# A change to a kernel

A Trainium2 kernel in Tile for eight cores. Each change is traced through the code before it is run; then its result is given, and at the end why.

## The inputs

From the reference program:

~~~python
D_MODEL = 1024
BATCH = 1
SEQ = 1024
DEPTH = 1
CHUNK = 64
D_POOL = D_MODEL // 2
POOL_WINDOWS = (2, 4, 8, 16)
POOL_GROUPS = len(POOL_WINDOWS)
POOL_GC = D_POOL // POOL_GROUPS
D_MLSTM = D_MODEL // 2
N_HEADS = 4
HEAD_DIM = D_MLSTM // N_HEADS
CONV_K = 4
N_GROUPS = 4
EXPERTS_PER_GROUP = 8
N_EXPERTS = N_GROUPS * EXPERTS_PER_GROUP
TOP_K = 2
D_EXPERT = D_MODEL // 2
MOE_BLOCK = 128
EPS = 1e-6
SPLIT_SIZES = (D_POOL, D_MLSTM, D_MLSTM, D_MLSTM, D_MLSTM, N_HEADS, N_HEADS, D_MODEL, D_MODEL)
N_IN = sum(SPLIT_SIZES)
kernel_name = "hybrid_pool_mlstm_hmoe_block"
_drawn_inputs = setup_float32
def setup_float32(seed: int = 0) -> dict:
    key = jax.random.key(0)
    ks = jax.random.split(key, 24)
    nrm = jax.random.normal
    f32 = jnp.float32
    x = nrm(ks[0], (BATCH, SEQ, D_MODEL), f32)
    g_mix = 1.0 + 0.1 * nrm(ks[1], (DEPTH, D_MODEL), f32)
    w_in = nrm(ks[2], (DEPTH, D_MODEL, N_IN), f32) * D_MODEL ** -0.5
    b_i = 0.1 * nrm(ks[3], (DEPTH, N_HEADS), f32)
    b_f = jnp.linspace(3.0, 6.0, N_HEADS, dtype=f32)[None] + 0.1 * nrm(ks[4], (DEPTH, N_HEADS), f32)
    b_if = jnp.concatenate([b_i, b_f], axis=-1)
    conv_q = nrm(ks[5], (DEPTH, CONV_K, D_MLSTM), f32) * CONV_K ** -0.5
    conv_k = nrm(ks[6], (DEPTH, CONV_K, D_MLSTM), f32) * CONV_K ** -0.5
    g_head = 1.0 + 0.1 * nrm(ks[7], (DEPTH, D_MLSTM), f32)
    w_pool = nrm(ks[8], (DEPTH, POOL_GROUPS, POOL_GC, POOL_GC), f32) * POOL_GC ** -0.5
    pool_scale = 1.0 + 0.1 * nrm(ks[9], (DEPTH, D_POOL), f32)
    w_br_a = nrm(ks[10], (DEPTH, D_POOL, D_MODEL), f32) * D_POOL ** -0.5
    w_br_b = nrm(ks[11], (DEPTH, D_MLSTM, D_MODEL), f32) * D_MLSTM ** -0.5
    w_out = nrm(ks[12], (DEPTH, D_MODEL, D_MODEL), f32) * D_MODEL ** -0.5
    g_ffn = 1.0 + 0.1 * nrm(ks[13], (DEPTH, D_MODEL), f32)
    w_rg = nrm(ks[14], (DEPTH, D_MODEL, N_GROUPS), f32) * D_MODEL ** -0.5
    b_rg = 0.01 * nrm(ks[15], (DEPTH, N_GROUPS), f32)
    w_re = nrm(ks[16], (DEPTH, D_MODEL, N_EXPERTS), f32) * D_MODEL ** -0.5
    b_re = 0.01 * nrm(ks[17], (DEPTH, N_EXPERTS), f32)
    w_e_gate = nrm(ks[18], (DEPTH, N_EXPERTS, D_MODEL, D_EXPERT), f32) * D_MODEL ** -0.5
    w_e_up = nrm(ks[19], (DEPTH, N_EXPERTS, D_MODEL, D_EXPERT), f32) * D_MODEL ** -0.5
    w_e_down = nrm(ks[20], (DEPTH, N_EXPERTS, D_EXPERT, D_MODEL), f32) * D_EXPERT ** -0.5
    g_final = 1.0 + 0.1 * nrm(ks[21], (D_MODEL,), f32)
    return {"x": x, "g_mix": g_mix, "w_in": w_in, "b_if": b_if, "conv_q": conv_q,
            "conv_k": conv_k, "g_head": g_head, "w_pool": w_pool, "pool_scale": pool_scale,
            "w_br_a": w_br_a, "w_br_b": w_br_b, "w_out": w_out, "g_ffn": g_ffn,
            "w_rg": w_rg, "b_rg": b_rg, "w_re": w_re, "b_re": b_re, "w_e_gate": w_e_gate,
            "w_e_up": w_e_up, "w_e_down": w_e_down, "g_final": g_final}
def setup_float32(seed=0):
    import zlib
    import numpy as np
    out = dict(_drawn_inputs(seed))
    spreads = {}
    factors = {'b_rg': 42.114, 'b_re': 6.237}
    for name, (base, spread) in spreads.items():
        noise = np.random.default_rng([zlib.crc32(name.encode()), seed]).standard_normal(out[name].shape)
        drawn = base * np.exp(spread * noise) if base else spread * noise
        out[name] = __import__('jax').numpy.asarray(drawn.astype(out[name].dtype))
    for name, factor in factors.items():
        out[name] = (out[name] * factor).astype(out[name].dtype)
    return out
def setup_inputs():
    return {k: jnp.asarray(v).astype(jnp.bfloat16) for k, v in setup_float32(0).items()}
~~~

## The kernel

This version passes the check below. Parts that the changes do not touch are left out, as marked.

~~~python
import numpy as np
import ml_dtypes
import concourse.bass as bass
import concourse.tile as tile
from concourse import mybir
from concourse.kernels.custom_comms import mesh
BF = mybir.dt.bfloat16
F32 = mybir.dt.float32
I32 = mybir.dt.int32
U32 = mybir.dt.uint32
ALU = mybir.AluOpType
ACTF = mybir.ActivationFunctionType
AX = mybir.AxisListType
GROUPS = [list(range(8))]
NEG = -1.0e30
EPS = 1e-6
KSC = 128 ** -0.5
WINS = (2, 4, 8, 16)
def input_shard_spec():
    return {}
def _tables():
    p = np.arange(128)
    ident = np.eye(128, dtype=np.float32)
    su = (p[:, None] < p[None, :]).astype(np.float32)
    ones = np.ones((128, 128), np.float32)
    iota1 = np.broadcast_to(p[None, :] + 1.0, (128, 128)).astype(np.float32)
    maskneg = np.where(p[:, None] <= p[None, :], 0.0, NEG).astype(np.float32)
    rd = np.zeros((128, 8, 4, 5), np.float32)
    rd[..., 0] = p[:, None, None]
    rd[..., 1] = np.arange(8)[None, :, None]
    rd[..., 2] = 1.0
    cb = np.concatenate([ident, su, ones, iota1, maskneg, rd.reshape(128, 160)], axis=1)
    band = np.zeros((8, 128, 4, 128), np.float32)
    bandh = np.zeros((8, 16, 4, 128), np.float32)
    for c in range(8):
# ... lines 36 to 59 left out
    return (cb.astype(bf), band.reshape(8, 128, 512).astype(bf),
            bandh.reshape(8, 16, 512).astype(bf), pc, cf)
_DBG = None
def kernel(tc, ins, outs):
    nc = tc.nc
    out = outs[0]
    V, S, T, GP, SY = nc.vector, nc.scalar, nc.tensor, nc.gpsimd, nc.sync
# ... lines 67 to 72 left out
    def dbg(name, ap):
        if _DBG is not None and name in _DBG:
            d = nc.dram_tensor("dbg_" + name, list(ap.shape), ap.dtype)
            SY.dma_start(out=d[tuple(slice(None) for _ in ap.shape)], in_=ap)
    Hd = nc.dram_tensor("h_all", [1024, 1024], BF)
    Hm = nc.dram_tensor("h_mine", [128, 1024], BF)
    Yd = nc.dram_tensor("y_part", [1024, 1024], BF)
    pid = SY.partition_id()
    pidm = SY.snap((pid + 7) % 8, min_val=0, max_val=7)
    with (
# ... lines 83 to 87 left out
    ):
        def bank(shape, dt=F32):
            return ps.tile(shape, dt, tag="b", name="bk")
        xt = act.tile([128, 1024], BF, name="xt")
        xh = wk.tile([16, 1024], BF, tag="s2", bufs=6, name="xh")
        SY.dma_start(out=xt[:], in_=ins["x"][0, bass.ds(pid * 128, 128), :])
        SY.dma_start(out=xh[:], in_=ins["x"][0, bass.ds(pidm * 128 + 112, 16), :])
        cb = cst.tile([128, 800], BF, name="cb")
        S.dma_start(out=cb[:], in_=t_cb[:, :])
        ident, su, ones = cb[:, 0:128], cb[:, 128:256], cb[:, 256:384]
        iota1, maskneg = cb[:, 384:512], cb[:, 512:640]
        rd = cb[:, 640:800].rearrange("p (t g c) -> p t g c", t=8, g=4)
        rows = cst.tile([44, 128], BF, name="rows")
        S.dma_start(out=rows[0:16, :], in_=ins["conv_q"][0].rearrange("j (h c) -> (j h) c", c=128))
        S.dma_start(out=rows[16:32, :], in_=ins["conv_k"][0].rearrange("j (h c) -> (j h) c", c=128))
        S.dma_start(out=rows[32:40, :], in_=ins["g_mix"][0].rearrange("(k c) -> k c", c=128))
        S.dma_start(out=rows[40:44, :], in_=ins["pool_scale"][0].rearrange("(k c) -> k c", c=128))
        cf = cst.tile([128, 672], F32, name="cf")
        S.dma_start(out=cf[:], in_=t_cf[:, :])
        identf = cf[:, 0:128]
        sel = cf[0:4, 128:640].rearrange("p (h m) -> p h m", h=4)
        scan01 = cf[:, 640:672]
        pc = cst.tile([128, 20], F32, name="pc")
        SY.dma_start(out=pc[:], in_=t_pc[bass.ds(pid, 1), :, :].rearrange("a p c -> (a p) c"))
        wif = cst.tile([128, 8, 8], BF, name="wif")
        win = ins["w_in"][0].rearrange("(k p) n -> p k n", p=128)
        SY.dma_start(out=wif[:], in_=win[:, :, 2560:2568])
        bif = cst.tile([4, 2], BF, name="bif")
        S.dma_start(out=bif[:], in_=ins["b_if"][0].rearrange("(a h) -> h a", a=2))
        def wtile(src, eng=SY, n=512, k=8):
            t = wp.tile([128, k, n], BF, tag="w8", name="w8")
            eng.dma_start(out=t[:], in_=src)
            return t
        diag = act.tile([128, 32, 128], BF, tag="gd", name="diag")
# ... lines 122 to 125 left out
        band = cst.tile([128, 4, 128], BF, name="band")
        SY.dma_start(out=band[:], in_=t_band[bass.ds(pid, 1), :, :].rearrange("a p (g t) -> (a p) g t", g=4))
        bandh = cst.tile([16, 4, 128], BF, name="bandh")
        SY.dma_start(out=bandh[:], in_=t_bandh[bass.ds(pid, 1), :, :].rearrange("a p (g t) -> (a p) g t", g=4))
        wpool = cst.tile([128, 4, 128], BF, name="wpool")
        SY.dma_start(out=wpool[:], in_=ins["w_pool"][0].rearrange("g c d -> c g d"))
        wo = wtile(win[:, :, 2048:2560])
        ghB = cst.tile([128, 512], BF, name="ghB")
        SY.dma_start(out=ghB[:], in_=ins["g_head"][0:1, :].broadcast_to([128, 512]))
# ... lines 135 to 139 left out
        gfB = cst.tile([128, 1024], BF, name="gfB")
        SY.dma_start(out=gfB[:], in_=ins["g_ffn"][0:1, :].broadcast_to([128, 1024]))
        V.tensor_scalar(out=gfB[:], in0=gfB[:], scalar1=32.0, scalar2=None, op0=ALU.mult)
        gnB = cst.tile([128, 1024], BF, name="gnB")
        SY.dma_start(out=gnB[:], in_=ins["g_final"][:].unsqueeze(0).broadcast_to([128, 1024]))
        V.tensor_scalar(out=gnB[:], in0=gnB[:], scalar1=32.0, scalar2=None, op0=ALU.mult)
        brB = cst.tile([128, 36], BF, name="brB")
        SY.dma_start(out=brB[:, 0:4], in_=ins["b_rg"][0:1, :].broadcast_to([128, 4]))
        SY.dma_start(out=brB[:, 4:36], in_=ins["b_re"][0:1, :].broadcast_to([128, 32]))
        wr = cst.tile([128, 8, 36], BF, name="wr")
        SY.dma_start(out=wr[:, :, 0:4], in_=ins["w_rg"][0].rearrange("(k p) n -> p k n", p=128))
        SY.dma_start(out=wr[:, :, 4:36], in_=ins["w_re"][0].rearrange("(k p) n -> p k n", p=128))
        zt = wk.tile([128, 1024], BF, tag="s2", bufs=6, name="zt")
        GP.memset(zt[:], 0.0)
        for i in range(8):
            SY.dma_start(out=Yd[i * 128:(i + 1) * 128, :], in_=zt[:])
        weg = ins["w_e_gate"][0].rearrange("(g c) (k p) f -> c g p k f", c=8, p=128)
        weu = ins["w_e_up"][0].rearrange("(g c) (k p) f -> c g p k f", c=8, p=128)
        wed = ins["w_e_down"][0].rearrange("(g c) (k p) f -> c g p k f", c=8, p=128)
        ewt = []
        def load_expert(g):
            a = wtile(weg[bass.ds(pid, 1), g].rearrange("c p k f -> (c p) k f"))
            b = wtile(weu[bass.ds(pid, 1), g].rearrange("c p k f -> (c p) k f"))
            c = wtile(wed[bass.ds(pid, 1), g].rearrange("c p k f -> (c p) k f"), n=1024, k=4)
            ewt.append((a, b, c))
        colT = bank([128, 44], BF)
        T.transpose(colT[:], rows[:], ident[0:44, 0:44])
        col = cst.tile([128, 44], F32, name="col")
        V.tensor_copy(out=col[:], in_=colT[:])
# ... lines 169 to 171 left out
        sq = wk.tile([128, 1024], BF, tag="s2", bufs=6, name="sq")
        ss = act.tile([128, 2], F32, name="ss")
        S.activation(out=sq[:], in_=xt[:], func=ACTF.Square, accum_out=ss[:, 0:1])
        sqh = wk.tile([16, 1024], BF, tag="s2", bufs=6, name="sqh")
        S.activation(out=sqh[:], in_=xh[:], func=ACTF.Square, accum_out=ss[0:16, 1:2])
        rst = act.tile([128, 2], F32, name="rst")
        mh = cst.tile([128, 4], F32, name="mh")
        V.memset(mh[:], -0.5)
        def rstd_of(o, i):
            n = i.shape[0]
            V.tensor_scalar(out=o, in0=i, scalar1=1024.0 * EPS, scalar2=None, op0=ALU.add)
            GP.tensor_tensor(out=o, in0=o, in1=mh[0:n, 0:1], op=ALU.pow)
        rstd_of(rst[:, 0:1], ss[:, 0:1])
        rstd_of(rst[0:16, 1:2], ss[0:16, 1:2])
        hb = wk.tile([128, 1024], BF, tag="s2", bufs=6, name="hb")
        V.tensor_scalar(out=hb[:], in0=xt[:], scalar1=rst[:, 0:1], scalar2=32.0, op0=ALU.mult, op1=ALU.mult)
        hh = wk.tile([16, 1024], BF, tag="s2", bufs=6, name="hh")
        V.tensor_scalar(out=hh[:], in0=xh[:], scalar1=rst[0:16, 1:2], scalar2=pc[0:16, 0:1], op0=ALU.mult, op1=ALU.mult)
        hT = act.tile([128, 8, 144], BF, name="hT")
# ... lines 191 to 207 left out
        biff = act.tile([4, 2], F32, name="biff")
        V.tensor_copy(out=biff[:], in_=bif[:])
        G4 = wk.tile([4, 8, 128], F32, tag="f1024", name="G4")
        ig, fg, nf, lf, bc, aa, AA, nA = [G4[:, i, :] for i in range(8)]
        wl = nf
        V.tensor_scalar(out=fg, in0=gp_[:, 1, :], scalar1=biff[:, 1:2], scalar2=None, op0=ALU.add)
        V.tensor_scalar(out=ig, in0=gp_[:, 0, :], scalar1=biff[:, 0:1], scalar2=None, op0=ALU.add)
        V.scalar_tensor_tensor(out=nf, in0=fg, scalar=-1.0, in1=fg, op0=ALU.mult, op1=ALU.min)
        S.activation(out=nf, in_=nf, func=ACTF.Exp)
        S.activation(out=nf, in_=nf, func=ACTF.Ln, bias=1.0)
        V.scalar_tensor_tensor(out=lf, in0=fg, scalar=0.0, in1=nf, op0=ALU.min, op1=ALU.subtract)
        one4 = act.tile([4, 128], F32, name="one4")
        V.memset(one4[:], 1.0)
        V.tensor_tensor_scan(out=bc, data0=one4[:], data1=lf, initial=0.0, op0=ALU.mult, op1=ALU.add)
        V.tensor_tensor(out=aa, in0=ig, in1=bc, op=ALU.subtract)
        V.tensor_tensor_scan(out=AA, data0=aa, data1=aa, initial=NEG, op0=ALU.max, op1=ALU.max)
        V.tensor_scalar(out=nA, in0=AA, scalar1=-1.0, scalar2=None, op0=ALU.mult)
        st4 = act.tile([4, 4], F32, name="st4")
        V.tensor_copy(out=st4[:, 0:1], in_=bc[:, 127:128])
        V.tensor_tensor(out=st4[:, 1:2], in0=bc[:, 127:128], in1=AA[:, 127:128], op=ALU.add)
        V.tensor_scalar(out=st4[:, 2:3], in0=nA[:, 127:128], scalar1=float(np.log(KSC)), scalar2=None, op0=ALU.add)
        S.activation(out=wl, in_=aa, func=ACTF.Exp, bias=st4[:, 2:3])
# ... lines 230 to 232 left out
        cols = act.tile([128, 16], F32, name="cols")
        V.tensor_copy(out=cols[:], in_=cps[:])
# ... lines 235 to 238 left out
        E = act.tile([128, 4, 128], F32, name="E")
        for h in range(4):
            V.scalar_tensor_tensor(out=E[:, h, :], in0=nAb[:, h, :], scalar=a_c[:, h:h + 1], in1=maskneg, op0=ALU.add, op1=ALU.add)
        S.activation(out=E[:].rearrange("p h t -> p (h t)"), in_=E[:].rearrange("p h t -> p (h t)"), func=ACTF.Exp)
        d8 = act.tile([4, 8], F32, name="d8")
        V.tensor_scalar(out=d8[:, 0:4], in0=identf[0:4, 0:4], scalar1=st4[:, 0:1], scalar2=None, op0=ALU.mult)
        V.tensor_scalar(out=d8[:, 4:8], in0=identf[0:4, 0:4], scalar1=st4[:, 1:2], scalar2=None, op0=ALU.mult)
# ... lines 246 to 248 left out
        payf = act.tile([128, 266], F32, name="payf")
        pay = payf[:, 0:258].bitcast(BF)
        V.tensor_copy(out=payf[:, 258:266], in_=sps[:])
        qkT = []
        for qi, w in enumerate((wq, wk_)):
            zz = act.tile([128, 4, 144], BF, name=f"zz{qi}")
# ... lines 255 to 268 left out
            th = wk.tile([128, 512], F32, tag="th", name="th")
            S.activation(out=th[:], in_=cp[:].rearrange("p h t -> p (h t)"), func=ACTF.Tanh)
            qt = act.tile([128, 4, 128], BF, name=f"qT{qi}")
# ... lines 272 to 277 left out
        vx = act.tile([128, 4, 129], BF, name="vx")
        V.memset(vx[:, :, 128:129], 1.0)
        S.copy(out=vx[:, :, 0:128], in_=vp[:].rearrange("p (h e) -> p h e", h=4))
# ... lines 281 to 283 left out
        kw = act.tile([128, 4, 128], BF, name="kw")
# ... lines 285 to 295 left out
        gathf = act.tile([128, 8, 266], F32, tag="gd", name="gath")
        mesh.tile_mesh_allgather_device(tc, gathf[:], payf[:], "R p f -> S p R f", replica_groups=GROUPS)
        for g in range(2):
            load_expert(g)
# ... lines 300 to 302 left out
        st = act.tile([128, 4, 128], BF, name="st")
        V.scalar_tensor_tensor(out=st[:].rearrange("p h t -> p (h t)"), in0=sp[:].rearrange("p h t -> p (h t)"), scalar=KSC, in1=E[:].rearrange("p h t -> p (h t)"), op0=ALU.mult, op1=ALU.mult)
        loc = act.tile([128, 4, 129], F32, name="loc")
# ... lines 306 to 320 left out
        ub = act.tile([128, 512], BF, name="ub")
        S.copy(out=ub[:], in_=up[:])
        uhb = act.tile([16, 512], BF, name="uhb")
        S.copy(out=uhb[:], in_=uhp[:])
# ... lines 325 to 328 left out
        dT = act.tile([128, 4, 128], BF, name="dT")
        V.tensor_copy(out=dT[:], in_=dp[:])
# ... lines 331 to 333 left out
        ypT = act.tile([128, 4, 128], BF, name="ypT")
# ... lines 335 to 339 left out
        og = act.tile([128, 512], F32, name="og")
        S.activation(out=og[:], in_=op[:], func=ACTF.Tanh, scale=0.5)
        V.scalar_tensor_tensor(out=og[:], in0=og[:], scalar=1.0, in1=ghB[:], op0=ALU.add, op1=ALU.mult)
        tg = act.tile([128, 2, 1024], BF, name="tg")
# ... lines 344 to 349 left out
        ma = wk.tile([128, 1024], F32, tag="f1024", name="ma")
# ... lines 351 to 357 left out
        blm = act.tile([128, 4, 8], F32, name="blm")
        Bj = act.tile([128, 4, 8], F32, name="Bj")
        amj = act.tile([128, 4, 8], F32, name="amj")
        jm = pc[:, 1:9].unsqueeze(1).broadcast_to([128, 4, 8])
        jn = pc[:, 9:17].unsqueeze(1).broadcast_to([128, 4, 8])
        V.tensor_tensor(out=blm[:], in0=stg[:, :, 0:4].rearrange("p j h -> p h j"), in1=jm, op=ALU.mult)
        V.tensor_tensor(out=amj[:], in0=stg[:, :, 4:8].rearrange("p j h -> p h j"), in1=jn, op=ALU.add)
        V.tensor_tensor_scan(out=Bj[:].rearrange("p h j -> p (h j)"), data0=scan01, data1=blm[:].rearrange("p h j -> p (h j)"), initial=0.0, op0=ALU.mult, op1=ALU.add)
        V.tensor_tensor(out=amj[:], in0=amj[:], in1=Bj[:], op=ALU.subtract)
        mx = act.tile([128, 8], F32, name="mx")
        V.tensor_reduce(out=mx[:, 0:4], in_=amj[:], axis=AX.X, op=ALU.max)
        V.tensor_scalar(out=mx[:, 0:4], in0=mx[:, 0:4], scalar1=0.0, scalar2=None, op0=ALU.max)
        mp = act.tile([128, 4], F32, name="mp")
        V.tensor_tensor(out=mp[:], in0=mx[:, 0:4], in1=Bj[:, :, 7], op=ALU.add)
        V.tensor_tensor(out=amj[:], in0=amj[:], in1=mx[:, 0:4].unsqueeze(2).broadcast_to([128, 4, 8]), op=ALU.subtract)
        sj = act.tile([128, 4, 8], F32, name="sj")
        S.activation(out=sj[:].rearrange("p h j -> p (h j)"), in_=amj[:].rearrange("p h j -> p (h j)"), func=ACTF.Exp)
        sm = act.tile([128, 8, 4], F32, name="sm")
# ... lines 376 to 381 left out
        num = act.tile([128, 4, 129], F32, name="num")
        mv = act.tile([128, 4, 2], F32, name="mv")
        for hp in range(2):
            ips = [bank([128, 129]) for _ in range(2)]
            for j in range(2):
                h = hp * 2 + j
                for c in range(7):
                    sc = wk.tile([128, 129], BF, tag="sc", bufs=8, name="sc")
# ... lines 390 to 395 left out
                ti = wk.tile([128, 129], F32, tag="ti", name="ti")
                S.activation(out=ti[:], in_=ips[j][:], func=ACTF.Copy, scale=wi[:, h:h + 1])
                V.scalar_tensor_tensor(out=num[:, h, :], in0=loc[:, h, :], scalar=rl[:, h:h + 1], in1=ti[:], op0=ALU.mult, op1=ALU.add)
                bs = wk.tile([128, 6], F32, tag="bs", name="bs")
# ... lines 400 to 407 left out
        hm = act.tile([128, 512], BF, name="hm")
        for h in range(4):
            hn = wk.tile([128, 128], F32, tag="hn", name="hn")
            V.tensor_scalar(out=hn[:], in0=num[:, h, 0:128], scalar1=mv[:, h, 0:1], scalar2=rs_[:, h:h + 1], op0=ALU.subtract, op1=ALU.mult)
            V.tensor_tensor(out=hm[:, h * 128:(h + 1) * 128], in0=hn[:], in1=og[:, h * 128:(h + 1) * 128], op=ALU.mult)
        dbg("hm", hm[:])
# ... lines 414 to 416 left out
        hmT = act.tile([128, 4, 128], BF, name="hmT")
        V.tensor_copy(out=hmT[:, 0:2, :], in_=hmp[:, 0:2, :])
        S.copy(out=hmT[:, 2:4, :], in_=hmp[:, 2:4, :])
        mg = wk.tile([128, 1024], BF, tag="s2", bufs=6, name="mg")
        mT = wk.tile([128, 8, 128], BF, tag="s2", bufs=6, name="mT")
        for i in range(2):
# ... lines 423 to 426 left out
            mb = wk.tile([128, 512], F32, tag="th", name="mb")
# ... lines 428 to 433 left out
        x1 = act.tile([128, 1024], F32, name="x1")
        ss2 = act.tile([128, 4], F32, name="ss2")
        for i in range(2):
# ... lines 437 to 441 left out
            sq2 = wk.tile([128, 512], F32, tag="th", name="sq2")
            S.activation(out=sq2[:], in_=x1[:, sl], func=ACTF.Square, accum_out=ss2[:, i:i + 1])
        dbg("x1", x1[:])
        for g in range(2, 4):
            load_expert(g)
        V.tensor_tensor(out=ss2[:, 2:3], in0=ss2[:, 0:1], in1=ss2[:, 1:2], op=ALU.add)
        rstd_of(ss2[:, 3:4], ss2[:, 2:3])
        h2 = wk.tile([128, 1024], F32, tag="f1024", name="h2")
        hhi = wk.tile([128, 1024], BF, tag="s2", bufs=6, name="hhi")
        hlo = wk.tile([128, 1024], BF, tag="s2", bufs=6, name="hlo")
        V.scalar_tensor_tensor(out=h2[:], in0=x1[:], scalar=ss2[:, 3:4], in1=gfB[:], op0=ALU.mult, op1=ALU.mult)
        S.copy(out=hhi[:], in_=h2[:])
        V.tensor_tensor(out=hlo[:], in0=h2[:], in1=hhi[:], op=ALU.subtract)
        S.dma_start(out=Hm[:, :], in_=hhi[:])
        mesh.tile_mesh_allgather_device(tc, Hd[:, :], Hm[:, :], replica_groups=GROUPS, stream="h")
        h2T = []
        for src in (hhi, hlo):
            pt = bank([128, 8, 128], BF)
            for k in range(8):
                T.transpose(pt[:, k, :], src[:, k * 128:(k + 1) * 128], ident)
            d = wk.tile([128, 8, 128], BF, tag="s2", bufs=6, name="h2T" + str(len(h2T)))
            V.tensor_copy(out=d[:, 0:4, :], in_=pt[:, 0:4, :])
            S.copy(out=d[:, 4:8, :], in_=pt[:, 4:8, :])
            h2T.append(d)
        lg = bank([128, 36])
        for i in range(16):
            T.matmul(lg[:], lhsT=h2T[i // 8][:, i % 8, :], rhs=wr[:, i % 8, :], start=(i == 0), stop=(i == 15))
        L = act.tile([128, 36], F32, name="L")
        V.tensor_tensor(out=L[:], in0=lg[:], in1=brB[:], op=ALU.add)
        dbg("L", L[:])
        r_ = act.tile([128, 16], F32, name="r_")
        gmax, ngmax, Z, v1n, s2, zs, gw = [r_[:, i:i + 1] for i in range(7)]
        V.tensor_reduce(out=gmax, in_=L[:, 0:4], axis=AX.X, op=ALU.max)
        V.tensor_scalar(out=ngmax, in0=gmax, scalar1=-1.0, scalar2=None, op0=ALU.mult)
        ge = act.tile([128, 4], F32, name="ge")
        S.activation(out=ge[:], in_=L[:, 0:4], func=ACTF.Exp, bias=ngmax, accum_out=Z)
        gm = act.tile([128, 4], F32, name="gm")
        V.tensor_scalar(out=gm[:], in0=L[:, 0:4], scalar1=gmax, scalar2=NEG, op0=ALU.is_lt, op1=ALU.mult)
        el = act.tile([128, 4, 8], F32, name="el")
        V.tensor_tensor(out=el[:], in0=L[:, 4:36].rearrange("p (g e) -> p g e", g=4), in1=gm[:].unsqueeze(2).broadcast_to([128, 4, 8]), op=ALU.add)
        m8 = act.tile([128, 8], F32, name="m8")
# ... lines 483 to 485 left out
        ee = act.tile([128, 32], F32, name="ee")
        S.activation(out=ee[:], in_=elf, func=ACTF.Exp, bias=v1n)
        me = act.tile([128, 32], F32, name="me")
        V.scalar_tensor_tensor(out=me[:], in0=elf, scalar=m8[:, 1:2], in1=ee[:], op0=ALU.is_ge, op1=ALU.mult, accum_out=s2)
        V.tensor_tensor(out=zs, in0=Z, in1=s2, op=ALU.mult)
        V.reciprocal(out=gw, in_=zs)
        Gs = act.tile([128, 8, 4], F32, name="Gs")
        V.tensor_scalar(out=Gs[:].rearrange("p c g -> p g c"), in0=me[:].rearrange("p (g c) -> p g c", g=4), scalar1=gw, scalar2=None, op0=ALU.mult)
        GA = act.tile([128, 8, 4], F32, name="GA")
        mesh.tile_mesh_alltoall_device(tc, GA[:], Gs[:], "R p S f -> S p R f", replica_groups=GROUPS, stream="g")
        dbg("GA", GA[:])
        Mk = act.tile([128, 32], BF, name="Mk")
        GAf = GA[:].rearrange("p t g -> p (t g)")
        V.tensor_scalar(out=Mk[:], in0=GAf, scalar1=0.0, scalar2=None, op0=ALU.is_gt)
        V.tensor_copy(out=rd[:, :, :, 3], in_=GA[:])
        V.tensor_tensor(out=rd[:, :, :, 4], in0=GA[:], in1=rd[:, :, :, 3], op=ALU.subtract)
        pp = bank([128, 32])
        T.matmul(pp[:], lhsT=su, rhs=Mk[:], start=True, stop=False)
        for d in range(1, 8):
            T.matmul(pp[:, d * 4:32], lhsT=ones, rhs=Mk[:, 0:32 - 4 * d], start=False, stop=(d == 7))
        key = act.tile([128, 32], F32, name="key")
        V.scalar_tensor_tensor(out=key[:], in0=pp[:], scalar=1.0, in1=Mk[:], op0=ALU.add, op1=ALU.mult)
        idxg = act.tile([128, 4], U32, name="idxg")
        idxs = act.tile([128, 4], U32, name="idxs")
        gs = act.tile([128, 4], F32, name="gs")
        xgs = []
        for g in range(4):
            si = bank([128, 5])
            for t in range(8):
                oh = wk.tile([128, 128], BF, tag="oh", bufs=8, name="oh")
                V.tensor_scalar(out=oh[:], in0=iota1, scalar1=key[:, t * 4 + g:t * 4 + g + 1], scalar2=None, op0=ALU.is_equal)
                T.matmul(si[:], lhsT=oh[:], rhs=rd[:, t, g, :], start=(t == 0), stop=(t == 7))
            sic = wk.tile([128, 5], F32, tag="sic", bufs=4, name="sic")
            V.tensor_copy(out=sic[:], in_=si[:])
            ixf = wk.tile([128, 1], F32, tag="ixf", bufs=4, name="ixf")
            V.scalar_tensor_tensor(out=ixf[:], in0=sic[:, 1:2], scalar=128.0, in1=sic[:, 0:1], op0=ALU.mult, op1=ALU.add)
            V.tensor_copy(out=idxg[:, g:g + 1], in_=ixf[:])
            iv = wk.tile([128, 1], F32, tag="iv", bufs=4, name="iv")
            V.tensor_scalar(out=iv[:], in0=sic[:, 2:3], scalar1=-4096.0, scalar2=4096.0, op0=ALU.mult, op1=ALU.add)
            V.tensor_tensor(out=idxs[:, g:g + 1], in0=iv[:], in1=ixf[:], op=ALU.add)
            V.tensor_scalar(out=gs[:, g:g + 1], in0=sic[:, 3:4], scalar1=sic[:, 4:5], scalar2=0.5, op0=ALU.add, op1=ALU.mult)
            xg = wk.tile([128, 1024], BF, tag="xg", bufs=4, name="xg")
            GP.indirect_dma_start(out=xg[:], out_offset=None, in_=Hd[:, :],
                                  in_offset=bass.IndirectOffsetOnAxis(ap=idxg[:, g:g + 1], axis=0))
            xgs.append(xg)
        for g in range(4):
            xg = xgs[g]
            wg_, wu_, wd_ = ewt[g]
# ... lines 534 to 536 left out
            xgT = wk.tile([128, 8, 128], BF, tag="xgT", name="xgT")
            V.tensor_copy(out=xgT[:, 0:4, :], in_=pt[:, 0:4, :])
            S.copy(out=xgT[:, 4:8, :], in_=pt[:, 4:8, :])
            gps, ups = bank([128, 512]), bank([128, 512])
            for k in range(8):
                T.matmul(gps[:], lhsT=xgT[:, k, :], rhs=wg_[:, k, :], start=(k == 0), stop=(k == 7))
            for k in range(8):
                T.matmul(ups[:], lhsT=xgT[:, k, :], rhs=wu_[:, k, :], start=(k == 0), stop=(k == 7))
            th = wk.tile([128, 512], F32, tag="th", name="th2")
            S.activation(out=th[:], in_=gps[:], func=ACTF.Tanh, scale=0.5)
            V.scalar_tensor_tensor(out=th[:], in0=th[:], scalar=1.0, in1=gps[:], op0=ALU.add, op1=ALU.mult)
            hd = wk.tile([128, 512], BF, tag="hd", name="hd")
            V.tensor_tensor(out=hd[:], in0=th[:], in1=ups[:], op=ALU.mult)
            hp_ = bank([128, 4, 128], BF)
            for k in range(4):
                T.transpose(hp_[:, k, :], hd[:, k * 128:(k + 1) * 128], ident)
            hdT = wk.tile([128, 4, 128], BF, tag="hdT", name="hdT")
            V.tensor_copy(out=hdT[:, 0:2, :], in_=hp_[:, 0:2, :])
            S.copy(out=hdT[:, 2:4, :], in_=hp_[:, 2:4, :])
            ys = wk.tile([128, 1024], BF, tag="ys", name="ys")
            for i in range(2):
                yps = bank([128, 512])
                for k in range(4):
                    T.matmul(yps[:], lhsT=hdT[:, k, :], rhs=wd_[:, k, i * 512:(i + 1) * 512], start=(k == 0), stop=(k == 3))
                if i == 0:
                    V.tensor_scalar(out=ys[:, 0:512], in0=yps[:], scalar1=gs[:, g:g + 1], scalar2=None, op0=ALU.mult)
                else:
                    S.activation(out=ys[:, 512:1024], in_=yps[:], func=ACTF.Copy, scale=gs[:, g:g + 1])
            GP.indirect_dma_start(out=Yd[:, :], out_offset=bass.IndirectOffsetOnAxis(ap=idxs[:, g:g + 1], axis=0),
                                  in_=ys[:], in_offset=None, bounds_check=1023, oob_is_err=False)
        yrs = []
        for i in range(2):
            yr = wp.tile([128, 8, 512], BF, tag="w8", name="yr")
            mesh.tile_mesh_alltoall_device(tc, yr[:], Yd[:, i * 512:(i + 1) * 512], "R (S p) f -> S p R f", sizes={"S": 8}, replica_groups=GROUPS, stream=f"y{i}")
            yrs.append(yr)
        x2 = wk.tile([128, 1024], F32, tag="f1024", name="x2")
        ss3 = act.tile([128, 4], F32, name="ss3")
        for i in range(2):
# ... lines 575 to 579 left out
            sq3 = wk.tile([128, 512], F32, tag="th", name="sq3")
# ... lines 581 to 583 left out
        ob = wk.tile([128, 1024], BF, tag="s2", bufs=6, name="ob")
        V.scalar_tensor_tensor(out=ob[:], in0=x2[:], scalar=ss3[:, 3:4], in1=gnB[:], op0=ALU.mult, op1=ALU.mult)
        for i in range(2):
            sl = slice(i * 512, (i + 1) * 512)
            oa = wp.tile([128, 8, 512], BF, tag="w8", name="oa")
# ... lines 589 to 591 left out
~~~

## The check

Each version is built for the chip and then run in the instruction-level simulator with its race detector on. The run must end, and the outputs must be finite and agree with the reference within bounds. A version can fail by a data race, a semaphore race, a deadlock, NaN or inf, wrong values, a read of memory that it has not written, or a refusal by the build. The simulator fills memory that was never written with NaN and refuses most reads of bytes that still belong to an earlier tile. Tile gives a tile its slot at its first write; tiles of one tag take their slots in the order in which the code first writes them, while other ready work may be reordered; a deadlock over slots is found when the kernel is built. The race detector takes semaphore waits and drains, with what follows from them, as order. Queue order serves between TensorE's matmuls and transposes, except in the row-tile case below; on another engine it does not order a compute instruction's write after an earlier compute instruction's read, whatever the distance. It also counts as data races, when nothing orders them, two engines on one PSUM bank and 32-partition quadrant, reads included; two matmuls from different row tiles of one tiling mode into one bank and quadrant; and two Pool instructions in which different Q7 cores both read or both write the same 16 partitions, the cores being counted from each operand's start partition. A wait on an engine's compute instruction covers its earlier compute instructions. Most reads of SBUF or PSUM bytes last written under another tensor's name are refused, padding included.

## Change 1, to the kernel above

~~~diff
--- before.py
+++ after.py
@@ -25,11 +25,10 @@
     ones = np.ones((128, 128), np.float32)
     iota1 = np.broadcast_to(p[None, :] + 1.0, (128, 128)).astype(np.float32)
     maskneg = np.where(p[:, None] <= p[None, :], 0.0, NEG).astype(np.float32)
-    rd = np.zeros((128, 8, 4, 5), np.float32)
+    rd = np.zeros((128, 8, 4, 4), np.float32)
     rd[..., 0] = p[:, None, None]
-    rd[..., 1] = np.arange(8)[None, :, None]
-    rd[..., 2] = 1.0
-    cb = np.concatenate([ident, su, ones, iota1, maskneg, rd.reshape(128, 160)], axis=1)
+    rd[..., 1] = np.arange(8)[None, :, None] - 32.0
+    cb = np.concatenate([ident, su, ones, iota1, maskneg, rd.reshape(128, 128)], axis=1)
     band = np.zeros((8, 128, 4, 128), np.float32)
     bandh = np.zeros((8, 16, 4, 128), np.float32)
     for c in range(8):
@@ -59,7 +58,6 @@
     bf = ml_dtypes.bfloat16
     return (cb.astype(bf), band.reshape(8, 128, 512).astype(bf),
             bandh.reshape(8, 16, 512).astype(bf), pc, cf)
-_DBG = None
 def kernel(tc, ins, outs):
     nc = tc.nc
     out = outs[0]
@@ -70,13 +68,9 @@
     t_bandh = nc.inline_tensor(bandh_np, name="t_bandh")
     t_pc = nc.inline_tensor(pc_np, name="t_pc")
     t_cf = nc.inline_tensor(cf_np, name="t_cf")
-    def dbg(name, ap):
-        if _DBG is not None and name in _DBG:
-            d = nc.dram_tensor("dbg_" + name, list(ap.shape), ap.dtype)
-            SY.dma_start(out=d[tuple(slice(None) for _ in ap.shape)], in_=ap)
     Hd = nc.dram_tensor("h_all", [1024, 1024], BF)
-    Hm = nc.dram_tensor("h_mine", [128, 1024], BF)
-    Yd = nc.dram_tensor("y_part", [1024, 1024], BF)
+    Yd = [nc.dram_tensor(f"y_part{i}", [1024, 512], BF) for i in range(2)]
+    SYNC = mybir.DependencyInfo(mybir.DependencyClass.Sync, mybir.DependencyReason.DATA)
     pid = SY.partition_id()
     pidm = SY.snap((pid + 7) % 8, min_val=0, max_val=7)
     with (
@@ -92,11 +86,11 @@
         xh = wk.tile([16, 1024], BF, tag="s2", bufs=6, name="xh")
         SY.dma_start(out=xt[:], in_=ins["x"][0, bass.ds(pid * 128, 128), :])
         SY.dma_start(out=xh[:], in_=ins["x"][0, bass.ds(pidm * 128 + 112, 16), :])
-        cb = cst.tile([128, 800], BF, name="cb")
+        cb = cst.tile([128, 768], BF, name="cb")
         S.dma_start(out=cb[:], in_=t_cb[:, :])
         ident, su, ones = cb[:, 0:128], cb[:, 128:256], cb[:, 256:384]
         iota1, maskneg = cb[:, 384:512], cb[:, 512:640]
-        rd = cb[:, 640:800].rearrange("p (t g c) -> p t g c", t=8, g=4)
+        rd = cb[:, 640:768].rearrange("p (t g c) -> p t g c", t=8, g=4)
         rows = cst.tile([44, 128], BF, name="rows")
         S.dma_start(out=rows[0:16, :], in_=ins["conv_q"][0].rearrange("j (h c) -> (j h) c", c=128))
         S.dma_start(out=rows[16:32, :], in_=ins["conv_k"][0].rearrange("j (h c) -> (j h) c", c=128))
@@ -116,8 +110,12 @@
         S.dma_start(out=bif[:], in_=ins["b_if"][0].rearrange("(a h) -> h a", a=2))
         def wtile(src, eng=SY, n=512, k=8):
             t = wp.tile([128, k, n], BF, tag="w8", name="w8")
-            eng.dma_start(out=t[:], in_=src)
+            d = eng.dma_start(out=t[:], in_=src)
+            wloads.append(d)
+            if len(wloads) > 2:
+                tc.add_manual_dep(d.ins, wloads[-3].ins.name, SYNC, reason="at most two weight loads in flight")
             return t
+        wloads = []
         diag = act.tile([128, 32, 128], BF, tag="gd", name="diag")
         wq = wtile(win[:, :, 512:1024])
         wk_ = wtile(win[:, :, 1024:1536])
@@ -146,22 +144,24 @@
         brB = cst.tile([128, 36], BF, name="brB")
         SY.dma_start(out=brB[:, 0:4], in_=ins["b_rg"][0:1, :].broadcast_to([128, 4]))
         SY.dma_start(out=brB[:, 4:36], in_=ins["b_re"][0:1, :].broadcast_to([128, 32]))
-        wr = cst.tile([128, 8, 36], BF, name="wr")
-        SY.dma_start(out=wr[:, :, 0:4], in_=ins["w_rg"][0].rearrange("(k p) n -> p k n", p=128))
-        SY.dma_start(out=wr[:, :, 4:36], in_=ins["w_re"][0].rearrange("(k p) n -> p k n", p=128))
+        wrb = cst.tile([128, 8, 36], BF, name="wrb")
+        SY.dma_start(out=wrb[:, :, 0:4], in_=ins["w_rg"][0].rearrange("(k p) n -> p k n", p=128))
+        SY.dma_start(out=wrb[:, :, 4:36], in_=ins["w_re"][0].rearrange("(k p) n -> p k n", p=128))
+        wr = cst.tile([128, 8, 36], F32, name="wr")
+        GP.tensor_copy(out=wr[:], in_=wrb[:])
         zt = wk.tile([128, 1024], BF, tag="s2", bufs=6, name="zt")
         GP.memset(zt[:], 0.0)
         for i in range(8):
-            SY.dma_start(out=Yd[i * 128:(i + 1) * 128, :], in_=zt[:])
+            SY.dma_start(out=Yd[i // 4][(i % 4) * 256:(i % 4 + 1) * 256, :].rearrange("(p a) f -> p (a f)", a=2), in_=zt[:])
         weg = ins["w_e_gate"][0].rearrange("(g c) (k p) f -> c g p k f", c=8, p=128)
         weu = ins["w_e_up"][0].rearrange("(g c) (k p) f -> c g p k f", c=8, p=128)
         wed = ins["w_e_down"][0].rearrange("(g c) (k p) f -> c g p k f", c=8, p=128)
-        ewt = []
-        def load_expert(g):
-            a = wtile(weg[bass.ds(pid, 1), g].rearrange("c p k f -> (c p) k f"))
-            b = wtile(weu[bass.ds(pid, 1), g].rearrange("c p k f -> (c p) k f"))
-            c = wtile(wed[bass.ds(pid, 1), g].rearrange("c p k f -> (c p) k f"), n=1024, k=4)
-            ewt.append((a, b, c))
+        ewt = [[None] * 3 for _ in range(4)]
+        def load_gu(g):
+            ewt[g][0] = wtile(weg[bass.ds(pid, 1), g].rearrange("c p k f -> (c p) k f"))
+            ewt[g][1] = wtile(weu[bass.ds(pid, 1), g].rearrange("c p k f -> (c p) k f"))
+        def load_down(g):
+            ewt[g][2] = wtile(wed[bass.ds(pid, 1), g].rearrange("c p k f -> (c p) k f"), n=1024, k=4)
         colT = bank([128, 44], BF)
         T.transpose(colT[:], rows[:], ident[0:44, 0:44])
         col = cst.tile([128, 44], F32, name="col")
@@ -295,8 +295,8 @@
                 S.copy(out=pay[:, 258:516], in_=cl[:].rearrange("p h e -> p (h e)"))
         gathf = act.tile([128, 8, 266], F32, tag="gd", name="gath")
         mesh.tile_mesh_allgather_device(tc, gathf[:], payf[:], "R p f -> S p R f", replica_groups=GROUPS)
-        for g in range(2):
-            load_expert(g)
+        for g in range(3):
+            load_gu(g)
         sp = bank([128, 4, 128])
         for h in range(4):
             T.matmul(sp[:, h, :], lhsT=kT[:, h, :], rhs=qT[:, h, :], start=True, stop=True)
@@ -410,7 +410,6 @@
             hn = wk.tile([128, 128], F32, tag="hn", name="hn")
             V.tensor_scalar(out=hn[:], in0=num[:, h, 0:128], scalar1=mv[:, h, 0:1], scalar2=rs_[:, h:h + 1], op0=ALU.subtract, op1=ALU.mult)
             V.tensor_tensor(out=hm[:, h * 128:(h + 1) * 128], in0=hn[:], in1=og[:, h * 128:(h + 1) * 128], op=ALU.mult)
-        dbg("hm", hm[:])
         hmp = bank([128, 4, 128], BF)
         for h in range(4):
             T.transpose(hmp[:, h, :], hm[:, h * 128:(h + 1) * 128], ident)
@@ -433,6 +432,8 @@
             S.copy(out=mT[:, i * 4:(i + 1) * 4, :], in_=mp_[:])
         x1 = act.tile([128, 1024], F32, name="x1")
         ss2 = act.tile([128, 4], F32, name="ss2")
+        xg1 = wk.tile([128, 1024], F32, tag="f1024", name="xg1")
+        h2T = act.tile([128, 8, 128], F32, tag="gd", name="h2T")
         for i in range(2):
             xo = bank([128, 512])
             for k in range(8):
@@ -441,42 +442,34 @@
             V.scalar_tensor_tensor(out=x1[:, sl], in0=xo[:], scalar=0.5, in1=xt[:, sl], op0=ALU.mult, op1=ALU.add)
             sq2 = wk.tile([128, 512], F32, tag="th", name="sq2")
             S.activation(out=sq2[:], in_=x1[:, sl], func=ACTF.Square, accum_out=ss2[:, i:i + 1])
-        dbg("x1", x1[:])
-        for g in range(2, 4):
-            load_expert(g)
+            V.tensor_tensor(out=xg1[:, sl], in0=x1[:, sl], in1=gfB[:, sl], op=ALU.mult)
+            pt = bank([128, 4, 128])
+            for k in range(4):
+                kk = i * 4 + k
+                T.transpose(pt[:, k, :], xg1[:, kk * 128:(kk + 1) * 128], identf)
+            S.copy(out=h2T[:, i * 4:(i + 1) * 4, :], in_=pt[:])
+        load_gu(3)
+        for g in range(4):
+            load_down(g)
         V.tensor_tensor(out=ss2[:, 2:3], in0=ss2[:, 0:1], in1=ss2[:, 1:2], op=ALU.add)
         rstd_of(ss2[:, 3:4], ss2[:, 2:3])
-        h2 = wk.tile([128, 1024], F32, tag="f1024", name="h2")
         hhi = wk.tile([128, 1024], BF, tag="s2", bufs=6, name="hhi")
-        hlo = wk.tile([128, 1024], BF, tag="s2", bufs=6, name="hlo")
-        V.scalar_tensor_tensor(out=h2[:], in0=x1[:], scalar=ss2[:, 3:4], in1=gfB[:], op0=ALU.mult, op1=ALU.mult)
-        S.copy(out=hhi[:], in_=h2[:])
-        V.tensor_tensor(out=hlo[:], in0=h2[:], in1=hhi[:], op=ALU.subtract)
-        S.dma_start(out=Hm[:, :], in_=hhi[:])
-        mesh.tile_mesh_allgather_device(tc, Hd[:, :], Hm[:, :], replica_groups=GROUPS, stream="h")
-        h2T = []
-        for src in (hhi, hlo):
-            pt = bank([128, 8, 128], BF)
-            for k in range(8):
-                T.transpose(pt[:, k, :], src[:, k * 128:(k + 1) * 128], ident)
-            d = wk.tile([128, 8, 128], BF, tag="s2", bufs=6, name="h2T" + str(len(h2T)))
-            V.tensor_copy(out=d[:, 0:4, :], in_=pt[:, 0:4, :])
-            S.copy(out=d[:, 4:8, :], in_=pt[:, 4:8, :])
-            h2T.append(d)
+        S.activation(out=hhi[:, 0:512], in_=xg1[:, 0:512], func=ACTF.Copy, scale=ss2[:, 3:4])
+        V.tensor_scalar(out=hhi[:, 512:1024], in0=xg1[:, 512:1024], scalar1=ss2[:, 3:4], scalar2=None, op0=ALU.mult)
+        mesh.tile_mesh_allgather_device(tc, Hd[:, :], hhi[:], "R p f -> S (R p) f", replica_groups=GROUPS, stream="h")
         lg = bank([128, 36])
-        for i in range(16):
-            T.matmul(lg[:], lhsT=h2T[i // 8][:, i % 8, :], rhs=wr[:, i % 8, :], start=(i == 0), stop=(i == 15))
+        for k in range(8):
+            T.matmul(lg[:], lhsT=h2T[:, k, :], rhs=wr[:, k, :], start=(k == 0), stop=(k == 7))
         L = act.tile([128, 36], F32, name="L")
-        V.tensor_tensor(out=L[:], in0=lg[:], in1=brB[:], op=ALU.add)
-        dbg("L", L[:])
+        V.scalar_tensor_tensor(out=L[:], in0=lg[:], scalar=ss2[:, 3:4], in1=brB[:], op0=ALU.mult, op1=ALU.add)
         r_ = act.tile([128, 16], F32, name="r_")
         gmax, ngmax, Z, v1n, s2, zs, gw = [r_[:, i:i + 1] for i in range(7)]
         V.tensor_reduce(out=gmax, in_=L[:, 0:4], axis=AX.X, op=ALU.max)
+        gm = act.tile([128, 4], F32, name="gm")
+        V.tensor_scalar(out=gm[:], in0=L[:, 0:4], scalar1=gmax, scalar2=NEG, op0=ALU.is_lt, op1=ALU.mult)
         V.tensor_scalar(out=ngmax, in0=gmax, scalar1=-1.0, scalar2=None, op0=ALU.mult)
         ge = act.tile([128, 4], F32, name="ge")
         S.activation(out=ge[:], in_=L[:, 0:4], func=ACTF.Exp, bias=ngmax, accum_out=Z)
-        gm = act.tile([128, 4], F32, name="gm")
-        V.tensor_scalar(out=gm[:], in0=L[:, 0:4], scalar1=gmax, scalar2=NEG, op0=ALU.is_lt, op1=ALU.mult)
         el = act.tile([128, 4, 8], F32, name="el")
         V.tensor_tensor(out=el[:], in0=L[:, 4:36].rearrange("p (g e) -> p g e", g=4), in1=gm[:].unsqueeze(2).broadcast_to([128, 4, 8]), op=ALU.add)
         m8 = act.tile([128, 8], F32, name="m8")
@@ -487,87 +480,105 @@
         S.activation(out=ee[:], in_=elf, func=ACTF.Exp, bias=v1n)
         me = act.tile([128, 32], F32, name="me")
         V.scalar_tensor_tensor(out=me[:], in0=elf, scalar=m8[:, 1:2], in1=ee[:], op0=ALU.is_ge, op1=ALU.mult, accum_out=s2)
-        V.tensor_tensor(out=zs, in0=Z, in1=s2, op=ALU.mult)
+        V.tensor_scalar(out=zs, in0=s2, scalar1=Z, scalar2=2.0, op0=ALU.mult, op1=ALU.mult)
         V.reciprocal(out=gw, in_=zs)
         Gs = act.tile([128, 8, 4], F32, name="Gs")
         V.tensor_scalar(out=Gs[:].rearrange("p c g -> p g c"), in0=me[:].rearrange("p (g c) -> p g c", g=4), scalar1=gw, scalar2=None, op0=ALU.mult)
         GA = act.tile([128, 8, 4], F32, name="GA")
         mesh.tile_mesh_alltoall_device(tc, GA[:], Gs[:], "R p S f -> S p R f", replica_groups=GROUPS, stream="g")
-        dbg("GA", GA[:])
         Mk = act.tile([128, 32], BF, name="Mk")
         GAf = GA[:].rearrange("p t g -> p (t g)")
         V.tensor_scalar(out=Mk[:], in0=GAf, scalar1=0.0, scalar2=None, op0=ALU.is_gt)
-        V.tensor_copy(out=rd[:, :, :, 3], in_=GA[:])
-        V.tensor_tensor(out=rd[:, :, :, 4], in0=GA[:], in1=rd[:, :, :, 3], op=ALU.subtract)
-        pp = bank([128, 32])
-        T.matmul(pp[:], lhsT=su, rhs=Mk[:], start=True, stop=False)
+        pp = bank([128, 36])
+        T.matmul(pp[:, 0:32], lhsT=su, rhs=Mk[:], start=True, stop=False)
         for d in range(1, 8):
             T.matmul(pp[:, d * 4:32], lhsT=ones, rhs=Mk[:, 0:32 - 4 * d], start=False, stop=(d == 7))
+        for d in range(8):
+            T.matmul(pp[:, 32:36], lhsT=ones, rhs=Mk[:, d * 4:d * 4 + 4], start=(d == 0), stop=(d == 7))
         key = act.tile([128, 32], F32, name="key")
-        V.scalar_tensor_tensor(out=key[:], in0=pp[:], scalar=1.0, in1=Mk[:], op0=ALU.add, op1=ALU.mult)
+        V.scalar_tensor_tensor(out=key[:], in0=pp[:, 0:32], scalar=1.0, in1=Mk[:], op0=ALU.add, op1=ALU.mult)
+        GP.tensor_copy(out=rd[:, :, :, 2], in_=GA[:])
+        GP.tensor_tensor(out=rd[:, :, :, 3], in0=GA[:], in1=rd[:, :, :, 2], op=ALU.subtract)
+        cnt = act.tile([128, 4], I32, name="cnt")
+        V.tensor_scalar(out=cnt[:], in0=pp[:, 32:36], scalar1=1.0, scalar2=128.0, op0=ALU.max, op1=ALU.min)
         idxg = act.tile([128, 4], U32, name="idxg")
         idxs = act.tile([128, 4], U32, name="idxs")
         gs = act.tile([128, 4], F32, name="gs")
         xgs = []
+        for b in range(2):
+            si = bank([128, 2, 4])
+            for j in range(2):
+                g = b * 2 + j
+                for t in range(8):
+                    oh = wk.tile([128, 128], BF, tag="oh", bufs=8, name="oh")
+                    V.tensor_scalar(out=oh[:], in0=iota1, scalar1=key[:, t * 4 + g:t * 4 + g + 1], scalar2=None, op0=ALU.is_equal)
+                    T.matmul(si[:, j, :], lhsT=oh[:], rhs=rd[:, t, g, :], start=(t == 0), stop=(t == 7))
+            sic = wk.tile([128, 2, 4], F32, tag="sic", name="sic")
+            V.tensor_copy(out=sic[:], in_=si[:])
+            bs2 = slice(b * 2, b * 2 + 2)
+            ixf = wk.tile([128, 2], F32, tag="ixf", name="ixf")
+            V.scalar_tensor_tensor(out=ixf[:], in0=sic[:, :, 1], scalar=128.0, in1=sic[:, :, 0], op0=ALU.mult, op1=ALU.add)
+            V.tensor_scalar(out=idxg[:, bs2], in0=ixf[:], scalar1=4096.0, scalar2=1023.0, op0=ALU.add, op1=ALU.min)
+            V.tensor_scalar(out=idxs[:, bs2], in0=ixf[:], scalar1=4096.0, scalar2=None, op0=ALU.add)
+            V.tensor_tensor(out=gs[:, bs2], in0=sic[:, :, 2], in1=sic[:, :, 3], op=ALU.add)
+            for j in range(2):
+                g = b * 2 + j
+                xg = wk.tile([128, 1024], BF, tag="xg", bufs=4, name="xg")
+                GP.indirect_dma_start(out=xg[:], out_offset=None, in_=Hd[:, :],
+                                      in_offset=bass.IndirectOffsetOnAxis(ap=idxg[:, g:g + 1], axis=0))
+                xgs.append(xg)
+        nregs = []
         for g in range(4):
-            si = bank([128, 5])
-            for t in range(8):
-                oh = wk.tile([128, 128], BF, tag="oh", bufs=8, name="oh")
-                V.tensor_scalar(out=oh[:], in0=iota1, scalar1=key[:, t * 4 + g:t * 4 + g + 1], scalar2=None, op0=ALU.is_equal)
-                T.matmul(si[:], lhsT=oh[:], rhs=rd[:, t, g, :], start=(t == 0), stop=(t == 7))
-            sic = wk.tile([128, 5], F32, tag="sic", bufs=4, name="sic")
-            V.tensor_copy(out=sic[:], in_=si[:])
-            ixf = wk.tile([128, 1], F32, tag="ixf", bufs=4, name="ixf")
-            V.scalar_tensor_tensor(out=ixf[:], in0=sic[:, 1:2], scalar=128.0, in1=sic[:, 0:1], op0=ALU.mult, op1=ALU.add)
-            V.tensor_copy(out=idxg[:, g:g + 1], in_=ixf[:])
-            iv = wk.tile([128, 1], F32, tag="iv", bufs=4, name="iv")
-            V.tensor_scalar(out=iv[:], in0=sic[:, 2:3], scalar1=-4096.0, scalar2=4096.0, op0=ALU.mult, op1=ALU.add)
-            V.tensor_tensor(out=idxs[:, g:g + 1], in0=iv[:], in1=ixf[:], op=ALU.add)
-            V.tensor_scalar(out=gs[:, g:g + 1], in0=sic[:, 3:4], scalar1=sic[:, 4:5], scalar2=0.5, op0=ALU.add, op1=ALU.mult)
-            xg = wk.tile([128, 1024], BF, tag="xg", bufs=4, name="xg")
-            GP.indirect_dma_start(out=xg[:], out_offset=None, in_=Hd[:, :],
-                                  in_offset=bass.IndirectOffsetOnAxis(ap=idxg[:, g:g + 1], axis=0))
-            xgs.append(xg)
+            n = T.value_load(cnt[0:1, g:g + 1], min_val=1, max_val=128)
+            sr = T.shape_register(g)
+            T.move_shape([sr], [[(1, n)]])
+            nregs.append(sr)
+        hds = []
         for g in range(4):
-            xg = xgs[g]
-            wg_, wu_, wd_ = ewt[g]
+            xg, sr = xgs[g], nregs[g]
+            wg_, wu_, _ = ewt[g]
             pt = bank([128, 8, 128], BF)
             for k in range(8):
                 T.transpose(pt[:, k, :], xg[:, k * 128:(k + 1) * 128], ident)
             xgT = wk.tile([128, 8, 128], BF, tag="xgT", name="xgT")
             V.tensor_copy(out=xgT[:, 0:4, :], in_=pt[:, 0:4, :])
             S.copy(out=xgT[:, 4:8, :], in_=pt[:, 4:8, :])
-            gps, ups = bank([128, 512]), bank([128, 512])
-            for k in range(8):
-                T.matmul(gps[:], lhsT=xgT[:, k, :], rhs=wg_[:, k, :], start=(k == 0), stop=(k == 7))
-            for k in range(8):
-                T.matmul(ups[:], lhsT=xgT[:, k, :], rhs=wu_[:, k, :], start=(k == 0), stop=(k == 7))
+            gu = []
+            for w in (wg_, wu_):
+                o = bank([128, 4, 128])
+                for f in range(4):
+                    for k in range(8):
+                        oo, xx = o[:, f, :], xgT[:, k, :]
+                        if k > 0:
+                            oo, xx = oo.shape_from_register(sr), xx.shape_from_register(sr)
+                        T.matmul(oo, lhsT=w[:, k, f * 128:(f + 1) * 128], rhs=xx, start=(k == 0), stop=(k == 7))
+                gu.append(o[:].rearrange("p f t -> p (f t)"))
             th = wk.tile([128, 512], F32, tag="th", name="th2")
-            S.activation(out=th[:], in_=gps[:], func=ACTF.Tanh, scale=0.5)
-            V.scalar_tensor_tensor(out=th[:], in0=th[:], scalar=1.0, in1=gps[:], op0=ALU.add, op1=ALU.mult)
-            hd = wk.tile([128, 512], BF, tag="hd", name="hd")
-            V.tensor_tensor(out=hd[:], in0=th[:], in1=ups[:], op=ALU.mult)
-            hp_ = bank([128, 4, 128], BF)
-            for k in range(4):
-                T.transpose(hp_[:, k, :], hd[:, k * 128:(k + 1) * 128], ident)
-            hdT = wk.tile([128, 4, 128], BF, tag="hdT", name="hdT")
-            V.tensor_copy(out=hdT[:, 0:2, :], in_=hp_[:, 0:2, :])
-            S.copy(out=hdT[:, 2:4, :], in_=hp_[:, 2:4, :])
-            ys = wk.tile([128, 1024], BF, tag="ys", name="ys")
-            for i in range(2):
+            S.activation(out=th[:], in_=gu[0], func=ACTF.Tanh, scale=0.5)
+            V.scalar_tensor_tensor(out=th[:], in0=th[:], scalar=1.0, in1=gu[0], op0=ALU.add, op1=ALU.mult)
+            hd = wk.tile([128, 4, 128], BF, tag="hd", bufs=4, name="hd")
+            V.tensor_tensor(out=hd[:].rearrange("p f t -> p (f t)"), in0=th[:], in1=gu[1], op=ALU.mult)
+            hds.append(hd)
+        yrs = []
+        for i in range(2):
+            prev = []
+            for g in range(4):
+                wd_ = ewt[g][2]
                 yps = bank([128, 512])
                 for k in range(4):
-                    T.matmul(yps[:], lhsT=hdT[:, k, :], rhs=wd_[:, k, i * 512:(i + 1) * 512], start=(k == 0), stop=(k == 3))
-                if i == 0:
-                    V.tensor_scalar(out=ys[:, 0:512], in0=yps[:], scalar1=gs[:, g:g + 1], scalar2=None, op0=ALU.mult)
+                    T.matmul(yps[:], lhsT=hds[g][:, k, :], rhs=wd_[:, k, i * 512:(i + 1) * 512], start=(k == 0), stop=(k == 3))
+                ys = wk.tile([128, 512], BF, tag="ys", bufs=4, name="ys")
+                if g % 2 == 0:
+                    V.tensor_scalar(out=ys[:], in0=yps[:], scalar1=gs[:, g:g + 1], scalar2=None, op0=ALU.mult)
                 else:
-                    S.activation(out=ys[:, 512:1024], in_=yps[:], func=ACTF.Copy, scale=gs[:, g:g + 1])
-            GP.indirect_dma_start(out=Yd[:, :], out_offset=bass.IndirectOffsetOnAxis(ap=idxs[:, g:g + 1], axis=0),
-                                  in_=ys[:], in_offset=None, bounds_check=1023, oob_is_err=False)
-        yrs = []
-        for i in range(2):
+                    S.activation(out=ys[:], in_=yps[:], func=ACTF.Copy, scale=gs[:, g:g + 1])
+                d = GP.indirect_dma_start(out=Yd[i][:, :], out_offset=bass.IndirectOffsetOnAxis(ap=idxs[:, g:g + 1], axis=0),
+                                          in_=ys[:], in_offset=None, bounds_check=1023, oob_is_err=False)
+                for q in prev:
+                    tc.declare_no_dep(d.ins, q.ins, reason="disjoint rows")
+                prev.append(d)
             yr = wp.tile([128, 8, 512], BF, tag="w8", name="yr")
-            mesh.tile_mesh_alltoall_device(tc, yr[:], Yd[:, i * 512:(i + 1) * 512], "R (S p) f -> S p R f", sizes={"S": 8}, replica_groups=GROUPS, stream=f"y{i}")
+            mesh.tile_mesh_alltoall_device(tc, yr[:], Yd[i][:, :], "R (S p) f -> S p R f", sizes={"S": 8}, replica_groups=GROUPS, stream=f"y{i}")
             yrs.append(yr)
         x2 = wk.tile([128, 1024], F32, tag="f1024", name="x2")
         ss3 = act.tile([128, 4], F32, name="ss3")
@@ -582,9 +593,9 @@
         V.tensor_tensor(out=ss3[:, 2:3], in0=ss3[:, 0:1], in1=ss3[:, 1:2], op=ALU.add)
         rstd_of(ss3[:, 3:4], ss3[:, 2:3])
         ob = wk.tile([128, 1024], BF, tag="s2", bufs=6, name="ob")
-        V.scalar_tensor_tensor(out=ob[:], in0=x2[:], scalar=ss3[:, 3:4], in1=gnB[:], op0=ALU.mult, op1=ALU.mult)
         for i in range(2):
             sl = slice(i * 512, (i + 1) * 512)
+            V.scalar_tensor_tensor(out=ob[:, sl], in0=x2[:, sl], scalar=ss3[:, 3:4], in1=gnB[:, sl], op0=ALU.mult, op1=ALU.mult)
             oa = wp.tile([128, 8, 512], BF, tag="w8", name="oa")
             mesh.tile_mesh_allgather_device(tc, oa[:], ob[:, sl], "R p f -> S p R f", replica_groups=GROUPS, stream=f"o{i}")
             SY.dma_start(out=out[0, :, sl].rearrange("(r p) f -> p r f", r=8), in_=oa[:])
~~~

### Trace

1. Hunks in order.
- `_tables`: `rd` goes from 5 to 4 fields. Field 1 becomes `t - 32`, the ones field goes, and `cb` is 640+128 = 768 columns.
- `dbg` and `Hm` go. `Yd` becomes two [1024, 512] DRAM tensors, and `SYNC` is defined.
- `cb` and `rd` slices shrink to match.
- `wtile` records loads in `wloads` and adds an edge to the load two before.
- `wrb` (bf16) is copied by Pool to `wr` (F32). Zero fill goes to the two `Yd`. `load_expert` splits into `load_gu` and `load_down`.
- Tag `w8`: three `load_gu` after the first gather; `load_gu(3)` and four downs after x1.
- `xg1` (tag `f1024`), `h2T` F32 (tag `gd`), and fp32 transposes inside the x1 loop.
- `hhi` is scaled from `xg1` and gathered directly. The router uses 8 fp32 matmuls and scales its result.
- `gm` moves up; a factor 2 enters `zs`.
- `pp` grows to 36 columns with a second group; `cnt` is new; `rd` is filled by Pool.
- Indices are made in pairs; shape registers bound the gate and up matmuls; `hd` comes out transposed.
- The down projection loops halves outside experts; scatters carry `declare_no_dep`.
- `ob` is written per half.

2. Index encoding. A filled slot has one matching token: `sic[...,0] = p` and `sic[...,1] = t - 32`, both exact in bf16. `ixf = 128(t-32)+p`. For t=0, p=0 it is -4096, and +4096 gives 0. For t=5, p=17 it is -3439, giving 657. For t=7, p=127 it is -3073, giving 1023. An empty slot has `ixf = 0`: `idxs = 4096`, above `bounds_check=1023`, so it is skipped, and `idxg = min(4096, 1023) = 1023`, a legal row. No negative number reaches U32, and the removed ones field is not needed.

3. Gate scale. `gs` lost its 0.5, and `zs` is now `s2*Z*2`, so `gw` is halved. `Mk` tests `> 0`, which halving does not alter for normal values. Fields 2 and 3 hold the bf16 high part and the remainder, added into `gs`. Equal.

4. `rd` fields 2 and 3 on Pool. `GP.tensor_copy(out=rd[:, :, :, 2], in_=GA[:])` then a `GP.tensor_tensor` that reads it. All operands are SBUF and start at partition 0, so each Q7 core reads what it wrote itself. The readers, the `si` matmuls, come later in code and take a tracked dependency. `iota1` occupies other columns of `cb`. `wr` from `wrb` is similar: both DMAs cover columns 0:36 before the copy.

5. `pp` in one bank. Group one: `pp[:, 0:32]` with start, then `pp[:, d*4:32]` for d=1..7. Group two: `pp[:, 32:36]` with start at d=0. Does the second start destroy the first? The Trainium skill's PSUM page says `first_mm` clears bits over the whole bank and not data; two groups conflict only when both are open. Group one has seen its last matmul in code order, and all these matmuls become ready with `Mk`, so no readiness difference asks for another order. The readers `key` and `cnt` are traced after both groups, so neither meets a write in the same bank. Column sum over d=0..7 with `ones` is the count per g on every partition; `cnt` is clamped to 1..128.

6. `si` as [128, 2, 4]: j=1's start at t=0 follows j=0's t=7. j=0's data survives. `oh` turns over 8 buffers, each released by its matmul. `sic[:, :, 1]` and `ixf` are both [128, 2].

7. Shape registers. `T.value_load(cnt[0:1, g:g+1], min_val=1, max_val=128)`, then `move_shape([sr], [[(1, n)]])`: a single free dimension with step 1 and count n. It matches `o[:, f, :]` and `xgT[:, k, :]`, both contiguous over 128. Do columns at or above n hold unwritten PSUM? At k=0 the plain `oo, xx` write all 128 columns with start. For n=40, k=1..7 add into columns 0..39; columns 40..127 keep the k=0 product, finite since the gathered row 1023 is real. Those tokens have `idxs = 4096`, so their rows are dropped. For n=128 everything is complete; n=1 (an empty expert) also has all rows dropped. Slots fill from 0 upward because key is a running rank plus 1, so the filled slots are exactly below the count.

8. Starts among f in one bank: f=1's k=0 clears bits after f=0's k=7; f=0's data stays. `o` is 4*128*4 = 2048 bytes, one bank. `o` has intermediate features on partitions and tokens on the free axis, so `hd[:, k, :]` is [features, tokens], a legal lhsT against `wd_[:, k, ...]` whose rows are `(k p)`. The removed transposes are thus not missed. `hds` keeps four tiles and `bufs=4` covers them. Vector operations with `gu` take one PSUM input each.

9. Router. `xg1 = x1*gfB` with gfB carrying 32; `rstd_of` gives (ss+1024 eps)^-0.5. `hhi` equals the former h2, and `lg*rstd + brB` equals the old logits, since the row scale commutes. Transposes use `identf`, F32 like `xg1`, into an F32 bank of 2048 bytes. `h2T` halves are written at i=0 and i=1 before the matmuls; each token is an lhsT column, so `L` rows are tokens. A bf16 hi/lo pair becomes full fp32, no coarser.

10. Tag `gd`: diag 8192 bytes, gath 8512, h2T 4096, so the slot does not grow. Gath's uses (`stg` and the combine loop) feed `num`, `hm` and x1, which h2T depends on. Even with one slot, h2T waits for them without a cycle. `f1024`: xg1 takes h2's place, allocated after `ma`; its last reader is `hhi`, long before x2.

11. `hhi` as gather source. "R p f -> S (R p) f" leaves each rank with rows R*128+p, which matches index 128t+p. The helper already took an SBUF source for `payf` and a DRAM destination for `Hd`. `hhi` is entirely written by two engines, columns 0:512 and 512:1024, before it.

12. `w8` slots. Could halves-outside order stall? Six tiles are loaded after the first gather, as before. Then gate/up 3 and four downs. Gate/up use releases its tiles without needing any down. All four downs live through i=1, while `yr` for i=0 wants one more slot: five in all, and the six gate/up tiles earlier in flight, formerly two whole experts, were served. The load edges point from each load to one two earlier in code, the same direction as slot order, so no cycle forms. `wloads` is assigned before the first call. The pool sizes are in lines left out.

13. Scatters. `tc.declare_no_dep(d.ins, q.ins, ...)` removes the order among four scatters into one `Yd[i]`. Are the rows really disjoint? `gm` masks every group below `gmax`, so a token reaches one group unless two fp32 logits tie; a core holds one expert of each group. So a token appears under at most one g, and skipped rows write nothing. Does the zero fill precede every one? The first scatter waits for it on the Pool queue, and later ones issue afterwards. Does the exchange wait for all four? It reads `Yd[i]`; whether history keeps all four writers after a no-dep declaration is builder behaviour not printed. Nothing printed shows a lost edge. Zero fill: 4 pieces of 256 rows, viewed [128, 1024], cover all 1024 rows of each half.

14. Remaining: `ob` halves are written before each gather. `zs` uses the F32 column `Z` as pointer scalar. `cb` stays consistent at 768. Space moves by `wr` +1152 and `hd` growth against removed `hdT`; the total cannot be formed.

15. Weighing. Numbers, shapes and initialization close. The riskiest access is the unordered set of scatters into `Yd[i]`, closed by `op0=ALU.is_lt, op1=ALU.mult` in `gm`, which gives each token one group and so disjoint rows. Next is the bounded matmul, closed by `if k > 0:`. What remains is a possible race through the builder's history, not shown. The forecast is a pass.

Verdict before the run: it passes the check (chance of passing: 77 in 100).

### Result

The version passed the check.

## Why change 1 passed

A near version read memory that it had not written, or went out of bounds:

~~~text
concourse.bass_interp.WorkerFailure: Worker process crashed during simulation: 1 (exit code 1), 2 (exit code 1), 3 (exit code 1), 4 (exit code 1), 5 (exit code 1), 6 (exit code 1), 7 (exit code 1), 8 (exit code 1)
Worker 1 raised RuntimeError: Attempt to read data for psum tensor bk_1135 (id: 50) accessed memory that's potentially conflicting with
- bk_830 (line 84, id: 42)
(The other workers' errors are in this exception's `raised`, and on stderr.)
~~~

From that version to this one:

~~~diff
--- before.py
+++ after.py
@@ -549,6 +549,8 @@
                 for f in range(4):
                     for k in range(8):
-                        T.matmul(o[:, f, :].shape_from_register(sr), lhsT=w[:, k, f * 128:(f + 1) * 128],
-                                 rhs=xgT[:, k, :].shape_from_register(sr), start=(k == 0), stop=(k == 7))
+                        oo, xx = o[:, f, :], xgT[:, k, :]
+                        if k > 0:
+                            oo, xx = oo.shape_from_register(sr), xx.shape_from_register(sr)
+                        T.matmul(oo, lhsT=w[:, k, f * 128:(f + 1) * 128], rhs=xx, start=(k == 0), stop=(k == 7))
                 gu.append(o[:].rearrange("p f t -> p (f t)"))
             th = wk.tile([128, 512], F32, tag="th", name="th2")
~~~

The place most likely to break is the gate and up product, whose matmuls are cut to n tokens by `oo.shape_from_register(sr)`, while later instructions read all 128 columns: `S.activation(out=th[:], in_=gu[0], func=ACTF.Tanh, scale=0.5)` and the two products with `gu`. The line `if k > 0:` keeps it right. At k=0 the matmul is full width with `start=True`, so it writes all 128 columns of each `o[:, f, :]`; k=1..7 then add into the first n only.

The near version cut every k, so columns n to 127 of each `o[:, f, :]` still held an earlier tile. Its message says so: a read of `bk_1135` met bytes of `bk_830`. It does not name the reader; likely it is the Tanh or a product with `gu`. The deciding rule, a refused read of bytes that belong to an earlier tile, comes from the check and the message.

The unfinished columns do no harm. They hold a finite k=0 product of row 1023, which `scalar2=1023.0, op0=ALU.add, op1=ALU.min` gives every empty slot. Each is one token, hence one row of `yps`, with `idxs` = 0 + 4096, which `bounds_check=1023` skips. Slots fill from 0 because `key` is a running rank, so no filled slot lies at or beyond n, given at most 128 tokens per expert.

The trace in hindsight. Step 9 is loose in one phrase: the bf16 `hhi` matches the former `hhi` up to rounding, not the F32 `h2`. Step 7 decided it: it asked whether columns from n on hold unwritten PSUM and closed that with the full-width k=0 matmul, exactly what the near version lacked. Step 12 rested on pool sizes that are left out, step 10 partly on left-out uses of the gathered tile, and step 13 left the builder's history open. The pass does not show how these would behave on a chip.

To carry over. When a matmul's free size is bounded by a register, check that every PSUM column that later full-width reads touch has been written in the same tile, as here by a full-width `start` matmul in the group, and that the columns left incomplete are dropped downstream.
